# A change to a kernel

A Trainium2 kernel in raw Bass. Each change is traced through the code before it is run; then its result is given, and at the end why.

## The inputs

From the reference program:

~~~python
D_MODEL = 1024
BATCH = 1
SEQ = 512
DEPTH = 4
N_MIXERS = 3
N_A = (DEPTH + 2) // N_MIXERS
N_B = (DEPTH + 1) // N_MIXERS
N_C = DEPTH // N_MIXERS
DA_HEADS = 8
DA_HEAD_DIM = 64
DA_QK = 2 * DA_HEADS * DA_HEAD_DIM
DA_V = DA_HEADS * 2 * DA_HEAD_DIM
HG_EXPAND = 128
HG_HEADS = D_MODEL // HG_EXPAND
HG_KDIM = HG_EXPAND
HG_VDIM = D_MODEL // HG_HEADS
HG_FDIM = HG_HEADS * HG_KDIM
HG_CHUNK = 64
SW_Q_HEADS = 16
SW_KV_HEADS = 2
SW_HEAD_DIM = 64
SW_GROUP = SW_Q_HEADS // SW_KV_HEADS
SW_WINDOW = 128
SW_IN = SW_Q_HEADS * SW_HEAD_DIM + 2 * SW_KV_HEADS * SW_HEAD_DIM
N_BUCKETS = 32
MAX_DISTANCE = 128
N_BIAS_HEADS = 16
BLOCK = 128
D_FF = 4 * D_MODEL
PLE_DIM = 256
ALPHA = (2 * DEPTH) ** 0.25
BETA = (8 * DEPTH) ** -0.25
LN_EPS = 1e-5
RMS_EPS = 1e-6
DEPTH_2 = 1
CHUNK = 64
RET_HEADS = 4
RET_DK = 128
RET_DV = 256
RET_QK_WIDTH = RET_HEADS * RET_DK
RET_V_WIDTH = RET_HEADS * RET_DV
LRU_WIDTH = 1024
LRU_BLOCKS = 4
LRU_BLOCK = LRU_WIDTH // LRU_BLOCKS
LRU_CONV = 4
def setup_inputs(seed=0):
    out = dict(first_inputs(seed))
    for name, value in second_inputs(seed + 1).items():
        if name != "x":
            out[name + "_2"] = value
    return out
def setup_inputs(seed=0):
    import zlib
    import numpy as np
    out = dict(_drawn_inputs(seed))
    spreads = {}
    factors = {'hg_lower_bound': 8.0,
     'da_subln': 8.0,
     'hg_gnorm': 8.0,
     'sw_sinks': 8.0,
     'norm1_w_2': 3.611,
     'merge_gate_b_2': 8.0,
     'ret_gn_w_2': 22.941,
     'lru_conv_b_2': 9.074,
     'lru_b_r_2': 40.6,
     'lru_b_i_2': 27.887,
     'norm2_w_2': 12.755,
     'ffn_conv_b_2': 18.694,
     'norm_f_w_2': 8.097}
    for name, (base, spread) in spreads.items():
        noise = np.random.default_rng([zlib.crc32(name.encode()), seed]).standard_normal(out[name].shape)
        drawn = base * np.exp(spread * noise) if base else spread * noise
        out[name] = jnp.asarray(drawn.astype(out[name].dtype))
    for name, factor in factors.items():
        out[name] = (out[name] * factor).astype(out[name].dtype)
    return out
~~~

## The kernel

This version passes the check below. Parts that the changes do not touch are left out, as marked.

~~~python
import math
from contextlib import ExitStack
import numpy as np
import concourse.bass as bass
from concourse import mybir
F32 = mybir.dt.float32
F32R = mybir.dt.float32r
I32 = mybir.dt.int32
ALU = mybir.AluOpType
ACT = mybir.ActivationFunctionType
P = 128
S = 512
D = 1024
KT = D // P
# ... lines 15 to 27 left out
RING = 4
# ... lines 29 to 50 left out
    for layer in range(NL):
# ... lines 52 to 72 left out
    gate, both = (lambda n: w(6144 + n * 256)), (lambda n: ("lru_w_r_2", 0, -2, n))
# ... lines 74 to 82 left out
N_SLABS = len(PLAN.slabs)
# ... lines 84 to 92 left out
SLOT = [s for s, _ in SLOTS]
BEFORE = [b for _, b in SLOTS]
LANDED = [16 * (SLOT[:n + 1].count(SLOT[n]) - (SLOT[n] == 0)) for n in range(N_SLABS)]
# ... lines 96 to 103 left out
PIECES = [(0, 1), (1, 1), (2, 2), (4, 2), (6, 2)]
# ... lines 105 to 129 left out
        self.own, self.n, self.at, self.reg, self.per = own, {}, None, None, {}
    def sig(self, sem=None):
        sem = self.own if sem is None else sem
        self.n[sem.name] = self.n.get(sem.name, 0) + 1
        self.at = sem
        return sem, 1
# ... lines 136 to 150 left out
def build(nc, stream, xin, pin, pos, vecs, relb, onehot, eye, picks, decay, out):
    with ExitStack() as ctx:
# ... lines 153 to 159 left out
        raw, wlo, whi = [], [], []
# ... lines 161 to 170 left out
        gh = place("gh", [P, KT, S], F32R)
        gl = place("gl", [P, KT, S], F32R)
        vec = place("vec", [P, NVEC])
        ident = place("ident", [P, P])
        ones = place("ones", [P, P])
        pick = place("pick", [P, len(HG_LEVELS), P // 2], I32)
        small = place("small", [P, 256])
# ... lines 178 to 269 left out
        tab = a("tab", [33, 1280])
        rb = a("rb", [33, 16])
        tabo = a("tabo", [16, 1280])
# ... lines 273 to 276 left out
        proj = ctx.enter_context(nc.psum_tensor("proj", [P, 4, S], F32))
        mix = ctx.enter_context(nc.psum_tensor("mix", [P, 4, S], F32))
# ... lines 279 to 283 left out
        def sem(name):
            return ctx.enter_context(nc.semaphore(name))
        raw_in = [sem(f"raw_in{i}") for i in range(RING)]
        hi_done = sem("hi_done")
        split_done = sem("split_done")
        unit_done = sem("unit_done")
        rel = {"act": sem("banks_read_act"), "dve": sem("banks_read_dve")}
        xh_ready, xl_ready = sem("xh_ready"), sem("xl_ready")
        gh_ready, gl_ready = sem("gh_ready"), sem("gl_ready")
# ... lines 293 to 296 left out
        first_in = [sem(f"first_in{t}") for t in range(4)]
        first_hi, first_lo = sem("first_hi"), sem("first_lo")
        table_out, biased_sw = sem("table_out"), sem("biased_sw")
        biased = [sem(f"biased{i}") for i in range(HEADS)]
        m = {}
        def M(name):
# ... lines 303 to 309 stand in the diff
                     "rsc rmul rav r_turned r_centred bias_in0 bias_in1 sw_bias0 sw_bias1 hi_even "
                     "hg_av sw_scores sw_masked sw_negmax sw_expd sw_attn sw_transposed "
                     "sw_v_turned sw_v_copied sw_at_copied sw_av sw_out sw_hi sw_lo pos_in trig z_ret rvar rstdd tap tap2 gelu2 stored "
                     "six_lo weighted r_act u_act b_done hl_done z_lru mixed final_out lamsum lamexp lamprod").split():
            M(name)
        block = ctx.enter_context(nc.Block())
# ... lines 316 to 318 left out
        def _(sp):
            for t in range(4):
                sp.dma_start(raw[0][:, 2 * t:2 * t + 2].rearrange("p k n -> p (k n)"), stream[0, :, 512 * t:512 * t + 512]).then_inc(first_in[t], 16)
            for n in range(1, N_SLABS):
                if n < 3:
                    sp.wait_ge(x_in[n + 1], 16)
                elif n == 3:
                    sp.wait_ge(raw_in[2], 16)
                else:
                    sp.wait_ge(unit_done, PLAN.last_unit[BEFORE[n]] + 1)
                if n == RETURNED:
                    sp.wait_ge(gl_ready, 4 * (G_GEN["mixed"] + 1))
                if n == 2:
                    for dst, src in (vec[:, :], vecs), (ident[:, :], eye), (tab[:, :], onehot), (rb[0:32, :], relb):
# ... lines 333 to 335 left out
                sp.dma_start(raw[SLOT[n]][:, :, :].rearrange("p k n -> p (k n)"), stream[n]).then_inc(raw_in[SLOT[n]], 16)
            for hf in range(2):
                for t in range(KT // 2):
                    p2 = slice(2 * t, 2 * t + 2)
                    sp.wait_ge(M("final_out"), KT // 2 * hf + t + 1)
                    sp.dma_start(out[:, p2, cols(hf)], fin[:, p2, cols(hf)]).then_inc(M("stored"), 16)
            sp.wait_ge(M("stored"), KT * 16)
        @block.gpsimd
        def _(pool):
            def add_third(l, total, value, sem_):
                pool.wait_ge(sem_, 5 * l + 3)
                nc.gpsimd.tensor_tensor(total[:, :, cols(1)], total[:, :, cols(1)], value[:, :, cols(1)], ALU.add).then_inc(sem_, 1)
            def low_parts(l, hf, pieces):
                for p in pieces:
                    if l % 2 == 0 and hf == 0 and p == 2:
                        pool.wait_ge(rel["dve"], PLAN.released(NORM_UNITS[l] + 2)[1])
                        add_third(l, s1, h[:, 4:6, :], M("s1_added"))
                    if l % 2 == 0 and hf == 0 and p == 3:
                        pool.wait_ge(M("sq_done"), 6 * l + 5)
                        add_third(l, s2, sq[:, 0], M("s2_added"))
                    k, n = PIECES[p]
                    pool.wait_ge(M("ln_full"), 10 * l + 5 * hf + p + 1)
                    sem_ = M("half_x") if hf == 0 else xl_ready if p else M("low_even")
                    nc.gpsimd.tensor_tensor(xl[:, k:k + n, cols(hf)], h[:, k:k + n, cols(hf)], xh[:, k:k + n, cols(hf)].bitcast(F32), ALU.subtract)\
                        .then_inc(sem_, 1)
            def high_part(n):
                pool.wait_ge(raw_in[SLOT[n]], LANDED[n])
                nc.gpsimd.tensor_scalar(whi[SLOT[n]][:, :, :], raw[SLOT[n]][:, :, :], 1.0, 0.0, ALU.mult, ALU.add).then_inc(hi_done, 1)
            norm_at = {}
# ... lines 365 to 375 stand in the diff
                    if n == NORM_SLABS[l] + 6:
                        pool.wait_ge(M("s2_added"), 5 * l + 5)
                pool.wait_ge(split_done, n)
                if n == NORM_SLABS[9] + 7:
                    pool.wait_ge(xl_ready, 4 * (X_GEN["rms2"] + 1))
                high_part(n)
        @block.tensor
        def _(pe):
            def passes(out, wparts, xparts, first, last, check=False):
                (wh, wl), (ah, al) = wparts, xparts
                nc.tensor.matmul(out, wh, ah, start=first, stop=False, skip_group_check=check)
                nc.tensor.matmul(out, wh, al, start=False, stop=False, skip_group_check=check)
                return nc.tensor.matmul(out, wl, ah, start=False, stop=last, skip_group_check=check)
            def begin_unit(u):
                if u:
                    pe.wait_ge(split_done, PLAN.unit_slab[u] + 1)
# ... lines 392 to 394 left out
            def feature_chunk(u, k, kn, w0, operand):
                slot = SLOT[PLAN.unit_slab[u]]
                oh, ol = operand
                for j in range(2):
                    c = slice(j * P, (j + 1) * P)
                    last = passes(proj[:, 2 * (u % 2) + j, :], (whi[slot][:, w0 + k, c], wlo[slot][:, w0 + k, c]),
                                  (oh[:, k, :], ol[:, k, :]), k == 0, k == kn - 1)
                return last
            def token_chunk(u, k, kn, operand, c0=0, width=256, banks=(0, 1)):
# ... lines 404 to 406 left out
                for st in range(4):
                    o = proj[:, 2 * (u % 2) + banks[st // per], (st % per) * width:(st % per + 1) * width]
                    t = slice(st * P, (st + 1) * P)
                    w = slice(c0, c0 + width)
                    ah, al, wh, wl = oh[:, k, t], ol[:, k, t], whi[slot][:, k, w], wlo[slot][:, k, w]
                    nc.tensor.matmul(o, ah, wh, start=k == 0 and st % per == 0, stop=False, skip_group_check=True)
                    nc.tensor.matmul(o, ah, wl, start=False, stop=False, skip_group_check=True)
                    last = nc.tensor.matmul(o, al, wh, start=False, stop=k == kn - 1, skip_group_check=True)
                return last
            def operand_wait(which, gen, k):
                if k % 2 == 0:
                    hi, lo = (xh_ready, xl_ready) if which == "x" else (gh_ready, gl_ready)
                    pe.wait_ge(hi, gen * 4 + k // 2 + 1)
                    pe.wait_ge(lo, gen * 4 + k // 2 + 1)
            X, G = (xh, xl), (gh, gl)
            def whole_unit(u, which, gen=None, token=False, kn=8, w0=0, operand=None):
# ... lines 423 to 428 left out
                last.then_inc(unit_done, 1)
# ... lines 430 to 436 left out
            def out_chunks(layer, first, end):
                for i in range(first, end):
# ... lines 439 to 444 left out
                    if k == 7:
                        last.then_inc(unit_done, 1)
            def out_halves(layer, first, end):
                for j, k in HALVES[first:end]:
                    u = PLAN.at[f"out{layer}"][1] + j
                    if k == 0:
                        pe.wait_ge(split_done, PLAN.unit_slab[u] + 1)
                    out_operand(layer, k)
                    last = half_chunk(u, k, 0, X, True, mix[:, j - 2, :])
                    if k == 7:
                        last.then_inc(M("half_done"), 1)
            def stats(l, hf):
                for q, total, sem_ in ((0, s1, M("s1_added")), (1, s2, M("s2_added"))):
# ... lines 458 to 460 left out
                    for t in range(2 * hf, 2 * hf + 2):
                        for part in range(2):
                            at = (2 * q + t % 2) * P
                            last = nc.tensor.matmul(mix[:, 0, at:at + P], total[:, part, t * P:(t + 1) * P], ones[:, :],
                                                    start=part == 0, stop=part == 1, skip_group_check=True)
                last.then_inc(M("stats"), 1)
# ... lines 467 to 474 left out
            def half_chunk(u, k, hf, operand, own_banks, bank=None):
                slot = SLOT[PLAN.unit_slab[u]]
                oh, ol = operand
                for j in range(2):
                    c = slice(j * P, (j + 1) * P)
                    o = proj[:, 2 * (u % 2) + hf, cols(j)] if own_banks else proj[:, 2 * (u % 2) + j, cols(hf)]
                    if bank is not None:
                        o = bank[:, cols(j)]
                    wh, wl, ah, al = whi[slot][:, k, c], wlo[slot][:, k, c], oh[:, k, cols(hf)], ol[:, k, cols(hf)]
                    nc.tensor.matmul(o, wh, ah, start=k == 0 and (j if own_banks else hf) == 0, stop=False, skip_group_check=True)
                    nc.tensor.matmul(o, wh, al, start=False, stop=False, skip_group_check=True)
                    last = nc.tensor.matmul(o, wl, ah, start=False, stop=k == 7, skip_group_check=True)
                return last
            def pair(ua, which, gen, made=None, read=None, halves=0):
                ub = ua + 1
                points = {}
                if made is not None:
                    late = made == 8 or halves == 2
                    points[(ua, 1, 6 if late else 4)] = (stats, made, 0)
                    points[(ub, 1, 1) if late else (ua, 1, 7)] = (spread, made, 0)
                if read is not None:
                    points[(ub, 0, 1) if read >= 8 else (ua, 0, 6)] = (stats, read, 1)
                    points[(ub, 0, 3 if read >= 8 else 0)] = (spread, read, 1)
                for u, hf in ((ua, 0), (ub, 0), (ua, 1), (ub, 1))[halves:]:
# ... lines 499 to 510 left out
                            operand_wait(which, gen, k)
                        last = half_chunk(u, k, hf, X if which == "x" else G, made is not None)
                    if hf:
                        last.then_inc(unit_done, 1)
                    elif made is not None:
                        last.then_inc(M("half_done"), 1)
            def start():
                pe.wait_ge(loaded, 16 * LOADS)
                pe.wait_ge(M("start_dve"), 1)
                for j in range(4):
# ... lines 521 to 540 stand in the diff
                def scores(k):
                    it = 32 * d + k
                    g, hh, qb = k // 8, k // 4 % 2, k % 4
                    if k % 8 == 0:
                        e, v = PLAN.released(u0 + 3 * g + 1)
                        pe.wait_ge(rel[e], v)
                    if it:
                        pe.wait_ge(M("masked"), 2 * it)
                    for mp in range(2):
                        r = slice(64 * mp, 64 * mp + 64)
# ... lines 551 to 573 left out
                    for kb in range(qb + 1):
                        last = nc.tensor.matmul(mix[:, 3, qb * P:(qb + 1) * P], da_v[:, g % 2, kb, hh * P:(hh + 1) * P],
                                                da_at[:, k % 2, kb * P:(kb + 1) * P], start=kb == 0, stop=kb == qb)
                    last.then_inc(M("av"), 1)
                def mean_square(k):
                    n = post_base(layer) + k // 4
# ... lines 580 to 588 stand in the diff
                for k in range(32 + 4):
                    if k < 32:
                        scores(k)
                    if k == 32:
                        pe.wait_ge(M("masked"), 64 * (d + 1))
                    if k >= 32:
# ... lines 595 to 613 left out
            def hg_mixer(layer):
                s0, u0 = PLAN.at[f"mix{layer}"]
                gen = G_GEN[f"in{layer}"]
                def chunk(g, c):
# ... lines 618 to 624 left out
                    if k == 7:
                        last.then_inc(unit_done, 1)
                def same_place(g):
# ... lines 628 to 631 left out
                    for hh in range(2):
                        for t in range(4):
                            c = slice(t * P, (t + 1) * P)
# ... lines 635 to 701 left out
            def sw_mixer(layer):
# ... lines 703 to 705 left out
                def chunk(g, c):
# ... lines 707 to 710 left out
                    if c == 7:
                        last.then_inc(unit_done, 1)
                def scores(k):
# ... lines 714 to 721 left out
                    k0 = max(n - 1, 0) * P
# ... lines 723 to 779 left out
            def ffn(layer):
                s0, u0 = PLAN.at[f"ffn{layer}"]
                pair(u0, "x", X_GEN[f"ln1{layer}"], read=2 * layer)
                for q in range(4):
                    for j in range(0 if q else 2, 4):
                        whole_unit(u0 + 8 * q + j, "x", X_GEN[f"ln1{layer}"])
# ... lines 786 to 791 stand in the diff
                elif layer == 1:
                    hg_mixer(layer)
                else:
                    sw_mixer(layer)
                s0, u0 = PLAN.at[f"out{layer}"]
                if layer % 3:
# ... lines 798 to 803 left out
                for j in range(4):
                    whole_unit(u0 + j, "p", kn=2, w0=2 * j, operand=(ph, plo))
                    if j == 0:
                        stats(2 * layer + 1, 1)
# ... lines 808 to 813 left out
            def ret_mixer():
                s0, u0 = PLAN.at["ret"]
                gen = G_GEN["in4"]
                def chunks(first, end):
                    for c in range(first, end):
# ... lines 819 to 822 left out
                        if k == 7:
                            last.then_inc(unit_done, 1)
# ... lines 825 to 875 left out
            for n in range(4):
                whole_unit(u0 + 3 * n, "g")
                for t in range(2):
# ... lines 879 to 883 left out
                    last.then_inc(unit_done, 1)
# ... lines 885 to 900 left out
            stats(10, 1)
            spread(10, 1)
        @block.scalar
        def _(act):
# ... lines 905 to 908 left out
            def banks(u):
                return proj[:, 2 * (u % 2):2 * (u % 2) + 2, :]
            def done(u):
                act.wait_ge(unit_done, u + 1)
            for t in range(4):
                p2 = slice(2 * t, 2 * t + 2)
                act.dma_start(h[:, p2, :], xin[:, p2, :]).then_inc(x_in[t], 16)
            act.wait_ge(M("start_dve"), 1)
            A(small[:, 253:254], small[:, 252:253], ACT.Copy).then_inc(*own.sig())
            for t in range(4):
                p2 = slice(2 * t, 2 * t + 2)
                act.wait_ge(x_in[t], 16)
                A(gh[:, p2, :], h[:, p2, :], ACT.Copy).then_inc(*own.sig(gh_ready))
            act.wait_ge(M("start_pe"), 1)
            A(tabo[:, :].rearrange("p (a b) -> p a b", a=4), mix[0:16, :, 0:320], ACT.Copy, scale=-1.0).then_inc(*own.sig(M("start_act")))
            mine()
            act.dma_start(bass.AP(tensor=table_da.tensor, offset=0, ap=[[8 * Q, 16], [Q + 16, 8], [1, 640]]),
# ... lines 926 to 932 stand in the diff
            mine()
            A(small[:, 44:52], small[:, 44:52], ACT.Exp, scale=-1.0).then_inc(*own.sig(M("lamexp")))
            act.wait_ge(table_out, 32)
            for hd in range(HEADS):
                act.dma_start(bias_da[2 * hd:2 * hd + 2].rearrange("m (c p) j -> (m c) p j", c=8),
                              bass.AP(tensor=table_da.tensor, offset=127 + 2 * hd * 8 * Q, ap=[[Q, 16], [-1, 16], [1, S]]))\
                    .then_inc(biased[hd], 16)
            def squares(l, j, hf=None):
                u = NORM_UNITS[l] + j
                if l == 8:
                    act.wait_ge(M("h_gate"), {(0, None): 1, (1, None): 2, (2, 0): 3, (3, 0): 4, (2, 1): 5, (3, 1): 6}[j, hf])
                elif hf == 0:
                    act.wait_ge(M("h_half"), 2 * (l if l < 8 else l - 1) + j - 1)
                else:
                    act.wait_ge(rel["dve"], PLAN.released(u)[1])
                if j >= 2:
                    act.wait_ge(M("s2_added"), 5 * l + 1)
                A(sq[:, j % 2, :, cols(hf)], h[:, 2 * j:2 * j + 2, cols(hf)], ACT.Square).then_inc(*own.sig(M("sq_done")))
            def warm(func):
                A(small[:, 253:254], small[:, 252:253], func).then_inc(*own.sig())
            def std(l, hf):
                v = mix[:, 0, 2 * P + 1:3 * P + 2:P]
                act.wait_ge(M("var_done"), 2 * l + hf + 1)
                A(v, v, ACT.Sqrt).then_inc(*own.sig(M("std_done")))
            def ln_pieces(l, hf, pieces):
                for p in pieces:
                    k0, n = PIECES[p]
                    act.wait_ge(M("ln_u"), 10 * l + 5 * hf + p + 1)
                    for k in range(k0, k0 + n):
                        A(xh[:, k, cols(hf)], h[:, k, cols(hf)], ACT.Identity, scale=col("ln_g", 8 * l + k), bias=col("ln_b", 8 * l + k))\
                            .then_inc(*own.sig(xh_ready if hf and k % 2 else None))
                    for k in range(k0, k0 + n):
                        A(h[:, k, cols(hf)], h[:, k, cols(hf)], ACT.Identity, scale=col("ln_g", 8 * l + k), bias=col("ln_b", 8 * l + k))\
                            .then_inc(*own.sig(M("ln_full") if k == k0 + n - 1 else None))
            def rms_chunks(l, hf, name, out_hi, hi_sem, first=0, end=KT):
                for k in range(first, end):
                    act.wait_ge(M("ln_u"), 80 + 16 * (l - 8) + 8 * hf + k + 1)
                    sem_ = hi_sem if hf and k % 2 else M("r_hi")
                    A(out_hi[:, k, cols(hf)], tln[:, k % 4, :], ACT.Copy, scale=col(name, k)).then_inc(*own.sig(sem_))
# ... lines 972 to 976 left out
            def head_std(n, buf):
# ... lines 978 to 981 left out
                A(buf[:, :], mix[:, 2, :], ACT.Ln, scale=1.0 / P, bias=small[:, 252:253]).then_inc(*own.sig(M("o_std")))
                mine()
                A(buf[:, :], buf[:, :], ACT.Exp, scale=-0.5).then_inc(*own.sig(M("o_rstd")))
            def da_mixer(d, layer):
# ... lines 986 to 1021 left out
                def at_copy(k):
# ... lines 1023 to 1026 left out
                    A(da_at[:, k % 2, 0:(qb + 1) * P], mix[:, 2, 0:(qb + 1) * P], ACT.Copy).then_inc(*own.sig(M("at_copied")))
                def head_hi(hd):
                    n = post_base(layer) + hd
                    act.wait_ge(M("o_norm"), n + 1)
                    A(xh[:, hd, :], post_on[:, :], ACT.Copy, scale=small[:, 10 + d:11 + d]).then_inc(*own.sig(xh_ready if hd % 2 else M("hi_even")))
# ... lines 1032 to 1056 left out
            def hg_mixer(layer):
# ... lines 1058 to 1080 left out
                def mean_squares(g):
# ... lines 1082 to 1090 left out
                    A(small[:, 216:224], small[:, 216:224], ACT.Sqrt, scale=1.0 / P, bias=small[:, 252:253]).then_inc(*own.sig(M("hg_std")))
# ... lines 1092 to 1098 left out
                def head_hi(hd):
                    act.wait_ge(M("z_done"), hd + 1)
                    A(xh[:, hd, :], hg_z[:, hd % 2, :], ACT.Copy).then_inc(*own.sig(xh_ready if hd % 2 else M("hi_even")))
# ... lines 1102 to 1117 left out
            def sw_mixer(layer):
# ... lines 1119 to 1125 left out
                def evac(g):
# ... lines 1127 to 1129 left out
                    A(sw_q[:, g % 2], banks(u0 + 1 + g), ACT.Copy, scale=-0.125).then_inc(*own.sig(rel["act"]))
                def exps(k):
# ... lines 1132 to 1138 left out
                    A(small[:, 140 + 4 * b:144 + 4 * b], small[:, 140 + 4 * b:144 + 4 * b], ACT.Exp).then_inc(*own.sig(M("sw_expd")))
                def at_copy(q):
# ... lines 1141 to 1143 left out
                    A(sw_at[:, q % 2], mix[:, 2, :].rearrange("p (a b) -> p a b", a=4), ACT.Copy).then_inc(*own.sig(M("sw_at_copied")))
                def hi(k):
# ... lines 1146 to 1150 left out
                    A(sw_o[:, k % 2], mix[:, 3, 0:256].rearrange("p (a b) -> p a b", a=2), ACT.Copy).then_inc(*own.sig(M("sw_out")))
# ... lines 1152 to 1158 left out
                for c in range(2):
                    r = slice(64 * c, 64 * c + 64)
                    A(sw_k[r, c, :], kb[r, :], ACT.Copy).then_inc(*own.sig(M("kcopy")))
                A(sw_vt[:, :], proj[:, 2 * (u0 % 2) + 1, :], ACT.Copy).then_inc(*own.sig(rel["act"]))
# ... lines 1163 to 1167 left out
                A(sw_v[:, :, :].rearrange("p s n -> p (s n)"), mix[:, 2, :], ACT.Copy).then_inc(*own.sig(M("sw_v_copied")))
# ... lines 1169 to 1181 left out
            def ffn(layer):
                s0, u0 = PLAN.at[f"ffn{layer}"]
                for q in range(4):
# ... lines 1185 to 1190 left out
                    for j in range(4):
                        u = u0 + 8 * q + j
                        done(u)
                        A(rl[:, :, :], banks(u), ACT.Relu).then_inc(*own.sig(M("relu_done")))
                        act.wait_ge(rel["dve"], PLAN.released(u)[1])
                        A(gh[:, 2 * j:2 * j + 2, :], hid[:, :, :], ACT.Copy).then_inc(*own.sig(gh_ready))
            for layer in range(NL):
# ... lines 1198 to 1217 left out
                A(ph[:, :, :], pf[:, :, :], ACT.Copy).then_inc(*own.sig(M("p_hi")))
# ... lines 1219 to 1230 left out
                def ple(j):
                    done(u0 + j)
                    A(po[:, 2 * j:2 * j + 2, :], banks(u0 + j), ACT.Copy).then_inc(*own.sig(rel["act"]))
# ... lines 1234 to 1244 left out
                for j in range(4 if layer < NL - 1 else 2):
# ... lines 1246 to 1249 left out
                    p2 = slice(2 * j, 2 * j + 2)
                    if layer < NL - 1:
                        act.wait_ge(M("h_new"), layer * 4 + j + 1)
                        A(gh[:, p2, :], h[:, p2, :], ACT.Copy).then_inc(*own.sig(gh_ready))
                    else:
                        squares(8, j)
            def gate_half(j, hf):
                u = NORM_UNITS[8] + j
                if hf == 0:
                    act.wait_ge(M("half_done"), 16 + j - 1)
                    act.wait_ge(M("h_gate"), j - 1)
                else:
                    done(u)
                A(sg[:, j % 2, :, cols(hf)], proj[:, 2 * (u % 2) + hf, :].rearrange("p (j t) -> p j t", j=2), ACT.Sigmoid).then_inc(*own.sig(rel["act"] if hf else M("sg_half")))
# ... lines 1264 to 1278 left out
            act.wait_ge(gl_ready, 4 * (G_GEN["in4"] + 1))
            act.dma_start(rt_d[:, :, :], decay).then_inc(M("decay_in"), 16)
            def ret_in(n):
# ... lines 1282 to 1285 left out
                A(rt_f[:, :, :], banks(u), ACT.Copy, scale=P ** -0.5 if n % 2 else 1.0).then_inc(*own.sig(rel["act"]))
            def ret_value(g, hh):
                u = u0 + 2 + 6 * g + hh
                done(u)
                A(rt_v[g][:, hh].rearrange("p (b s) n -> p b (s n)", b=2), banks(u), ACT.Copy).then_inc(*own.sig(rel["act"]))
# ... lines 1291 to 1302 left out
            def ret_centre(hd):
# ... lines 1304 to 1309 left out
                for t in range(4):
                    A(rt_o[:, t, :], mix[:, 2 + t // 2, t % 2 * 256:t % 2 * 256 + 256], ACT.Identity,
                      scale=small[:, 192 + t:193 + t], bias=small[:, 196 + t:197 + t]).then_inc(*own.sig(M("r_centred") if t == 3 else None))
            def ret_hi(hd):
                act.wait_ge(M("z_ret"), hd + 1)
                A(xh[:, 2 * hd:2 * hd + 2, :], rt_z[:, :, :], ACT.Copy).then_inc(*own.sig(xh_ready))
# ... lines 1316 to 1340 left out
            for j in range(4):
# ... lines 1342 to 1347 left out
                A(xh[:, 2 * j:2 * j + 2, :], xc[:, 2 * j:2 * j + 2, :], ACT.Copy).then_inc(*own.sig(xh_ready))
            s0, u0 = PLAN.at["lru"]
            act.wait_ge(rel["dve"], PLAN.released(PLAN.at["reto"][1] + 3)[1])
            for n in range(4):
# ... lines 1352 to 1364 left out
                for t in range(2):
                    k = 2 * n + t
                    A(la[:, t, :], lr[:, t, :], ACT.Exp, scale=small[:, 36 + k:37 + k]).then_inc(*own.sig())
                    A(lu[:, t, :], lr[:, t, :], ACT.Tanh, scale=small[:, 28 + k:29 + k]).then_inc(*own.sig(M("u_act")))
# ... lines 1369 to 1371 left out
            for j in range(4):
# ... lines 1373 to 1379 left out
                A(xh[:, 2 * j:2 * j + 2, :], lr[:, :, :], ACT.Copy).then_inc(*own.sig(xh_ready))
            for j in range(4):
                act.wait_ge(M("mixed"), j + 1)
                A(gh[:, 2 * j:2 * j + 2, :], mixt[:, 2 * j:2 * j + 2, :], ACT.Copy).then_inc(*own.sig(gh_ready))
# ... lines 1384 to 1397 left out
            for q in range(3):
                for j in range(4):
                    u = u0 + 12 * q + 2 * j
                    done(u)
                    act.wait_ge(gl_ready, 4 * (G_GEN["ffnb"] + q) + j)
                    for t in range(2):
                        k = 8 * q + 2 * j + t
                        A(cv[:, t, :], banks(u)[:, t, :], ACT.Identity, scale=col("fconvw", 48 + k), bias=col("fconvb", k)).then_inc(*own.sig(M("tap2")))
# ... lines 1406 to 1408 left out
                    A(gh[:, 2 * j:2 * j + 2, :], hid2[:, :, :], ACT.Copy).then_inc(*own.sig(gh_ready))
            def weighted(first, end, hf):
                for k in range(first, end):
                    A(fin[:, k, cols(hf)], h[:, k, cols(hf)], ACT.Copy, scale=col("normf", k)).then_inc(*own.sig(M("weighted") if k == end - 1 else None))
# ... lines 1413 to 1426 left out
        def _(dve):
# ... lines 1428 to 1431 left out
            def banks(u):
                return proj[:, 2 * (u % 2):2 * (u % 2) + 2, :]
            def done(u):
                dve.wait_ge(unit_done, u + 1)
            lo_next = [0]
            def low_parts(slab):
                while lo_next[0] <= min(slab, N_SLABS - 1):
                    n = lo_next[0]
                    dve.wait_ge(hi_done, n + 1)
                    V.tensor_tensor(wlo[SLOT[n]][:, :, :], raw[SLOT[n]][:, :, :], whi[SLOT[n]][:, :, :].bitcast(F32), ALU.subtract).then_inc(*own.sig(split_done))
                    lo_next[0] += 1
# ... lines 1443 to 1449 stand in the diff
            V.memset(rb[32:33, :], 1.0).then_inc(*own.sig(M("start_dve")))
            for t in range(4):
# ... lines 1452 to 1459 stand in the diff
            V.tensor_tensor(small[0:64, 0:4], lam[:, :, 0], lam[:, :, 1], ALU.mult).then_inc(*own.sig(M("lamprod")))
            lb = lambda j: col("lb", 8 * j, 8)
            mxl = small[:, 52:60]
            V.tensor_tensor(mxl, lb(0), lb(1), ALU.max).then_inc(*own.sig())
            for j in (2, 3):
# ... lines 1465 to 1471 left out
            dve.wait_ge(M("lamexp"), 1)
# ... lines 1473 to 1478 left out
            dve.wait_ge(M("lamexp"), 2)
            ex = lambda j: small[:, 64 + 8 * j:72 + 8 * j]
            V.tensor_tensor(mxl, ex(0), ex(1), ALU.add).then_inc(*own.sig())
            for j in (2, 3):
                mine()
                V.tensor_tensor(mxl, mxl, ex(j), ALU.add).then_inc(*own.sig())
# ... lines 1485 to 1489 left out
            V.tensor_scalar(small[:, 20:28], small[:, 12:20], -1.0, 1.0, ALU.mult, ALU.add).then_inc(*own.sig())
            dve.wait_ge(M("lamexp"), 3)
            e_, s_, s2_, p_ = small[:, 44:52], small[:, 52:60], small[:, 160:168], small[:, 168:176]
            V.tensor_scalar(s_, e_, 2.0, None, ALU.add).then_inc(*own.sig())
# ... lines 1494 to 1501 left out
            for c in (13, 11, 9, 7, 5, 3):
                mine()
                V.scalar_tensor_tensor(p_, p_, 1.0 / c, s2_, ALU.add, ALU.mult).then_inc(*own.sig())
            mine()
            V.scalar_tensor_tensor(p_, p_, 1.0, s_, ALU.add, ALU.mult).then_inc(*own.sig())
# ... lines 1507 to 1509 left out
            V.scalar_tensor_tensor(small[:, 28:36], p_, 16.0, e_, ALU.mult, ALU.add).then_inc(*own.sig())
# ... lines 1511 to 1524 left out
            def sums(l, j, hf=None):
# ... lines 1526 to 1528 left out
                for total, first, value, sem_ in pairs:
                    if total is s2:
                        dve.wait_ge(M("sq_done"), 6 * l + SQ_AT[j, hf])
# ... lines 1532 to 1534 left out
                    V.tensor_tensor(total[:, :, cols(hf)], first if j == 1 else total[:, :, cols(hf)], value, ALU.add).then_inc(*own.sig(sem_))
# ... lines 1536 to 1538 left out
            def norm_variance(l, hf):
# ... lines 1540 to 1542 left out
                dve.wait_ge(M("stats"), 2 * l + hf + 1)
                if l < 2 * NL:
# ... lines 1545 to 1548 left out
                    V.scalar_tensor_tensor(v, squared, 1.0 / D, q, ALU.mult, ALU.add).then_inc(*own.sig())
                    mine()
                    V.tensor_scalar(v, v, 0.0, LN_EPS, ALU.max, ALU.add).then_inc(*own.sig(M("var_done")))
                else:
                    V.tensor_scalar(v, squared, 1.0 / D, RMS_EPS, ALU.mult, ALU.add).then_inc(*own.sig(M("var_done")))
# ... lines 1554 to 1590 left out
            def border(l, scaled, apply):
                u, base = NORM_UNITS[l], NORM_SLABS[l]
                filled_tail = l in (0, 6)
                def half(j, hf):
                    if hf:
                        done(u + j)
                    else:
                        dve.wait_ge(M("half_done"), 2 * l + j - 1)
# ... lines 1599 to 1649 left out
            def da_mixer(d, layer):
                s0, u0 = PLAN.at[f"mix{layer}"]
                def mask(k):
# ... lines 1653 to 1658 left out
                    for mp in range(2):
                        c = 100 + 2 * (k % 2) + mp
                        V.tensor_tensor_reduce(out=da_s[:, k % 2, mp, 0:w], in0=mix[:, mp, 0:w], in1=da_b[:, hd % 2, mp, S - w:S],
                                               scale=1.0, scalar=3.0e38, op0=ALU.add, op1=ALU.min, accum_out=small[:, c:c + 1])\
# ... lines 1663 to 1671 left out
                def combine(k):
# ... lines 1673 to 1678 left out
                    V.scalar_tensor_tensor(da_a[:, k % 2, 0:w], da_s[:, k % 2, 0, 0:w], small[:, 176 + c:177 + c], da_t[:, k % 2, 0:w],
                                           ALU.mult, ALU.add).then_inc(*own.sig(M("attn")))
# ... lines 1681 to 1703 left out
            def hg_mixer(layer):
                s0, u0 = PLAN.at[f"mix{layer}"]
                def forget(g):
                    dve.wait_ge(rel["act"], PLAN.released(u0 + 4 * g)[1])
                    mine()
                    for t in range(2):
                        c = 2 * g + t
                        V.tensor_scalar(hg_f[:, t, :], hg_f[:, t, :], small[:, 20 + c:21 + c], small[:, 12 + c:13 + c], ALU.mult, ALU.add).then_inc(*own.sig())
                    mine()
                    V.tensor_scalar(hg_k[:, g % 2], hg_f[:, :, :], -1.0, 1.0, ALU.mult, ALU.add).then_inc(*own.sig(M("hg_keys")))
# ... lines 1714 to 1793 left out
            def sw_mixer(layer):
                s0, u0 = PLAN.at[f"mix{layer}"]
                xg = X_GEN[f"mix{layer}"]
                def mask(k):
# ... lines 1798 to 1814 left out
                    V.tensor_tensor(es, sink, nm, ALU.add).then_inc(*own.sig(M("sw_negmax")))
                def normal(k):
# ... lines 1817 to 1822 left out
                    V.tensor_tensor(r, ss, es, ALU.add).then_inc(*own.sig())
# ... lines 1824 to 1847 left out
            def ffn(layer):
                s0, u0 = PLAN.at[f"ffn{layer}"]
                r0, g0 = 16 * layer, 4 * G_GEN[f"ffn{layer}"]
                def angles(dst, quarter_turn):
# ... lines 1852 to 1861 left out
                    V.tensor_scalar(turn[:, :], ang[:, :], 1.0 / (2 * math.pi), quarter_turn, ALU.mult, ALU.add).then_inc(*own.sig())
                    mine()
                    V.tensor_scalar(turn[:, :], turn[:, :], MAGIC, None, ALU.add).then_inc(*own.sig())
# ... lines 1865 to 1867 left out
                    for c in (C1, C2, C3):
                        mine()
                        V.scalar_tensor_tensor(dst[:, :], turn[:, :], -c, src[:, :], ALU.mult, ALU.add).then_inc(*own.sig())
# ... lines 1871 to 1895 left out
            for layer in range(NL):
# ... lines 1897 to 1905 left out
                for j in range(4 if layer < NL - 1 else 2):
                    p2 = slice(2 * j, 2 * j + 2)
# ... lines 1908 to 1917 left out
            def gate_half(j, hf):
                p2 = slice(2 * j, 2 * j + 2)
# ... lines 1920 to 1927 left out
                V.tensor_tensor(h[:, p2, cols(hf)], h[:, p2, cols(hf)], g, ALU.add).then_inc(*own.sig(M("h_gate")))
# ... lines 1929 to 2016 left out
            for j in range(4):
# ... lines 2018 to 2025 left out
                p2 = slice(2 * j, 2 * j + 2)
                low_part(xl[:, p2, :], xc[:, p2, :], xh[:, p2, :], xl_ready, xh_ready, 4 * X_GEN["conv"] + j + 1)
            s0, u0 = PLAN.at["lru"]
            for n in range(4):
                p2 = slice(2 * n, 2 * n + 2)
# ... lines 2031 to 2046 left out
            for j in range(4):
                p2 = slice(2 * j, 2 * j + 2)
# ... lines 2049 to 2054 left out
            for j in range(4):
                p2 = slice(2 * j, 2 * j + 2)
# ... lines 2057 to 2168 left out
    for i, (name, j, k0, c0) in enumerate(PLAN.slabs):
# ... lines 2170 to 2202 left out
~~~

## The check

Each version is built for the chip and then run in the instruction-level simulator with its race detector on. The run must end, and the outputs must be finite and agree with the reference within bounds. A version can fail by a data race, a semaphore race, a deadlock, NaN or inf, wrong values, a read of memory that it has not written, or a refusal by the build. The simulator fills memory that was never written with NaN and refuses most reads of bytes that still belong to an earlier tile. The race detector takes semaphore waits and drains, with what follows from them, as order. Queue order serves between TensorE's matmuls and transposes, except in the row-tile case below; on another engine it does not order a compute instruction's write after an earlier compute instruction's read, whatever the distance. It also counts as data races, when nothing orders them, two engines on one PSUM bank and 32-partition quadrant, reads included; two matmuls from different row tiles of one tiling mode into one bank and quadrant; and two Pool instructions in which different Q7 cores both read or both write the same 16 partitions, the cores being counted from each operand's start partition. A wait on an engine's compute instruction covers its earlier compute instructions. Most reads of SBUF or PSUM bytes last written under another tensor's name are refused, padding included.

## Change 1, to the kernel above

~~~diff
--- before.py
+++ after.py
@@ -303,7 +303,7 @@
             if name not in m:
                 m[name] = sem(name)
             return m[name]
-        for name in ("start_pe start_act start_dve relu_done half_done h_half h_gate sg_half s1_added sq_done s2_added stats var_done "
+        for name in ("start_pe start_act start_dve ones_set relu_done half_done h_half h_gate sg_half s1_added sq_done s2_added stats var_done "
                      "std_done norm_ready spread ln_u ln_full low_even half_x half_r r_hi p_in p_hi p_lo h_new scores masked negmax expd coef second "
                      "attn transposed at_copied av o_sq o_ms o_std o_rstd o_norm z_done "
                      "hg_prod hg_sc hg_pick hg_far_copied hg_keys hg_std hg_rstd hg_normed hg_turned kdup kcopy rot_in rot_done decay_in "
@@ -365,11 +365,12 @@
             for l in range(2 * NL):
                 norm_at.setdefault(NORM_SLABS[l] + 6, []).append((l, 0, (0, 1, 2, 3, 4)))
                 norm_at.setdefault(NORM_SLABS[l] + 7 - l % 2, []).append((l, 1, (0, 1, 2, 3, 4)))
-            for t in range(4):
-                p2 = slice(2 * t, 2 * t + 2)
-                pool.wait_ge(first_in[t], 16)
-                nc.gpsimd.tensor_scalar(whi[0][:, p2], raw[0][:, p2], 1.0, 0.0, ALU.mult, ALU.add).then_inc(first_hi if t < 3 else hi_done, 1)
-            for n in range(1, N_SLABS):
+            for n in range(2):
+                for t in range(4):
+                    p2 = slice(2 * t, 2 * t + 2)
+                    pool.wait_ge(*((raw_in[1], LANDED[1]) if n else (first_in[t], 16)))
+                    nc.gpsimd.tensor_scalar(whi[n][:, p2], raw[n][:, p2], 1.0, 0.0, ALU.mult, ALU.add).then_inc(first_hi if t < 3 else hi_done, 1)
+            for n in range(2, N_SLABS):
                 for at in norm_at.get(n, ()):
                     low_parts(*at)
                 for l in (8, 9):
@@ -521,20 +522,33 @@
                     last = nc.tensor.matmul(mix[0:16, j, 0:320], rb[:, :], tab[:, j * 320:(j + 1) * 320], start=True, stop=True)
                 last.then_inc(M("start_pe"), 1)
                 pe.wait_ge(M("lamprod"), 1)
-                pe.wait_ge(M("start_act"), 1)
-                nc.tensor.matmul(mix[:, 0, 0:4], ones[0:64, :], small[0:64, 0:4], start=True, stop=True).then_inc(M("lamsum"), 1)
+                nc.tensor.matmul(mix[:, 0, 400:404], ones[0:64, :], small[0:64, 0:4], start=True, stop=True).then_inc(M("lamsum"), 1)
+            def first_chunks(k0):
+                t = k0 // 2 + 1
+                passes_ = ((whi[0], gh, ((gh_ready, t), (first_hi, t) if t < 4 else (hi_done, 1))),
+                           (whi[0], gl, ((gl_ready, t),)),
+                           (wlo[0], gh, ((first_lo, t) if t < 4 else (split_done, 1),)))
+                for i, (w_, x_, needs) in enumerate(passes_):
+                    for need in needs:
+                        pe.wait_ge(*need)
+                    for k in (k0, k0 + 1):
+                        for j in range(2):
+                            last = nc.tensor.matmul(proj[:, j, :], w_[:, k, j * P:(j + 1) * P], x_[:, k, :], start=k == 0 and i == 0,
+                                                    stop=k == 7 and i == 2, skip_group_check=True)
+                if k0 == 6:
+                    last.then_inc(unit_done, 1)
             def da_mixer(d, layer):
                 s0, u0 = PLAN.at[f"mix{layer}"]
                 gen = G_GEN[f"in{layer}"]
                 def chunk(g, c):
                     u = u0 + 3 * g + c // 8
                     k = c % 8
-                    if k == 0:
+                    if k == 0 and u > 1:
                         begin_unit(u)
                     if g == 0 and c < 8:
                         operand_wait("g", gen, k)
-                        if layer == 0 and k % 2 == 0:
-                            pe.wait_ge(*((first_lo, k // 2 + 1) if k < 6 else (split_done, 1)))
+                    if layer == 0 and g == 0 and c < 16 and k % 2 == 0:
+                        pe.wait_ge(*((first_lo, k // 2 + 4) if k < 6 else (split_done, 2)))
                     last = token_chunk(u, k, 8, G) if c // 8 == 2 else feature_chunk(u, k, 8, 0, G)
                     if k == 7:
                         last.then_inc(unit_done, 1)
@@ -580,9 +594,12 @@
                     pe.wait_ge(M("o_sq"), n + 1)
                     pe.wait_ge(M("at_copied"), 32 * d + min(k + 2, 32))
                     nc.tensor.matmul(mix[:, 2, :], ones[:, :], post_sq[:, :], start=True, stop=True).then_inc(M("o_ms"), 1)
-                for c in range(24):
+                if layer == 0:
+                    for k in (0, 2, 4, 6):
+                        first_chunks(k)
+                for c in range(0 if layer else 8, 24):
                     chunk(0, c)
-                    if layer == 0 and c == 7:
+                    if layer == 0 and c == 11:
                         start()
                 if layer == 0:
                     pe.wait_ge(M("lamexp"), 1)
@@ -786,6 +803,9 @@
                     for j in range(4 if q < 3 else 2):
                         whole_unit(u0 + 8 * q + 4 + j, "g", G_GEN[f"ffn{layer}"] + q)
                 pair(u0 + 30, "g", G_GEN[f"ffn{layer}"] + 3, made=2 * layer + 1)
+            pe.wait_ge(M("ones_set"), 1)
+            for i in range(22):
+                nc.tensor.matmul(mix[:, 3, 0:P], ones[:, :], ones[:, :], start=True, stop=True)
             for layer in range(NL):
                 if layer % 3 == 0:
                     da_mixer(layer // 3, layer)
@@ -926,7 +946,7 @@
                           tabo[:, 0:640].rearrange("m (a b) -> m a b", a=1).broadcast_to([16, 8, 640])).then_inc(table_out, 16)
             act.dma_start(table, tabo[:, :]).then_inc(table_out, 16)
             act.wait_ge(M("lamsum"), 1)
-            A(small[:, 4:8], mix[:, 0, 0:4], ACT.Exp).then_inc(*own.sig(M("lamexp")))
+            A(small[:, 4:8], mix[:, 0, 400:404], ACT.Exp).then_inc(*own.sig(M("lamexp")))
             act.wait_ge(M("start_dve"), 2)
             A(small[:, 64:96], small[:, 64:96], ACT.Exp).then_inc(*own.sig(M("lamexp")))
             A(small[:, 44:52], col("lamb", 0, 8), ACT.Abs).then_inc(*own.sig())
@@ -1443,7 +1463,7 @@
             def low_part(lo, full, hi, sem, hi_sem, hi_value):
                 dve.wait_ge(hi_sem, hi_value)
                 V.tensor_tensor(lo, full, hi.bitcast(F32), ALU.subtract).then_inc(*own.sig(sem))
-            V.memset(ones[:, :], 1.0).then_inc(*own.sig())
+            V.memset(ones[:, :], 1.0).then_inc(*own.sig(M("ones_set")))
             V.memset(small[:, :], 0.0).then_inc(*own.sig())
             mine()
             V.memset(small[:, 252:253], RMS_EPS).then_inc(*own.sig())
@@ -1452,8 +1472,10 @@
                 p2 = slice(2 * t, 2 * t + 2)
                 low_part(gl[:, p2, :], h[:, p2, :], gh[:, p2, :], gl_ready, gh_ready, t + 1)
                 low_part(wlo[0][:, p2], raw[0][:, p2], whi[0][:, p2], first_lo if t < 3 else split_done, *((first_hi, t + 1) if t < 3 else (hi_done, 1)))
-            lo_next[0] = 1
-            low_parts(1)
+            for t in range(4):
+                p2 = slice(2 * t, 2 * t + 2)
+                low_part(wlo[1][:, p2], raw[1][:, p2], whi[1][:, p2], first_lo if t < 3 else split_done, *((first_hi, t + 4) if t < 3 else (hi_done, 2)))
+            lo_next[0] = 2
             dve.wait_ge(loaded, 16 * LOADS)
             mine()
             lam = col("lam", 0, 8)[0:64, :].rearrange("p (a b) -> p a b", b=2)
~~~

### Trace

1. The diff, hunk by hunk.
 - Semaphore `ones_set` is added.
 - Pool: slabs 0 and 1 are both made in four pieces (`whi[n]`, `raw[n]`, `first_hi`, `hi_done`). The general loop starts at 2.
 - PE `start()`: the wait on `start_act` goes, and the lambda sum moves from `mix[:, 0, 0:4]` to `mix[:, 0, 400:404]`.
 - PE `first_chunks`: unit 0 runs pass by pass into `proj` banks 0 and 1.
 - PE `chunk`: `begin_unit` is skipped for unit 1, and the piece waits move to `first_lo` 4 to 6 and `split_done` 2.
 - PE loop: layer 0 starts at chunk 8, and `start()` comes after chunk 11.
 - PE warm-up: 22 matmuls of `ones` into `mix[:, 3, 0:P]`.
 - ACT: the lambda Exp reads columns 400 to 403.
 - DVE: the `ones` memset signals `ones_set`, and `wlo[1]` is made in four pieces.

2. Pool pieces. For n = 0, piece t waits `(first_in[t], 16)` and the counts reach `first_hi` 1, 2, 3 and `hi_done` 1. For n = 1 each piece waits `(raw_in[1], LANDED[1])`. If `SLOT[1]` is 1, which unprinted lines decide, `LANDED[1]` is 16 * (1 - 0) = 16. SP issues that load as `raw_in[SLOT[n]], 16`, so one load meets it. `first_hi` then goes to 4, 5, 6 and `hi_done` to 2. All increments of each semaphore come from Pool. Does the lost `pool.wait_ge(split_done, 1)` matter for n = 1? It preceded a first write to `whi[1]`, which has no earlier reader in the printed code. The loop at n = 2 still waits `split_done` 2. Closed.

3. DVE pieces. `wlo[0]` takes `first_hi` 1, 2, 3 and `hi_done` 1. `wlo[1]` takes `first_hi` t + 4 = 4, 5, 6 and then `hi_done` 2. Its signals are `first_lo` 4, 5, 6 and `split_done` 2. `lo_next[0] = 2` then makes the next general piece wait `hi_done` 3 and raise `split_done` to 3, so the numbering agrees with `split_done, n` in Pool.

4. `first_chunks`, trip k0 = 0: t = 1. Pass 0 waits `gh_ready` 1 and `first_hi` 1, pass 1 waits `gl_ready` 1, pass 2 waits `first_lo` 1. Trip k0 = 4 uses 3 for each. Trip k0 = 6 uses `gh_ready` 4, `hi_done` 1, `gl_ready` 4 and `split_done` 1. Each wait covers k0 and k0 + 1, which are piece p2 = 2(t - 1), 2(t - 1) + 1.
 Does the start flag clear a neighbour's sum? `start=k == 0 and i == 0` occurs once for j = 0 in bank 0 and once for j = 1 in bank 1. The Trainium skill's PSUM page confines the clear to one bank and the quadrants written. The last matmul has k = 7, i = 2, j = 1 and raises `unit_done` once. Operands keep the dtypes of `passes`. Closed.

5. Unit 1, chunks 8 to 15: with u0 = 0, u = 1 and `begin_unit` is skipped. At k = 0, 2, 4 the waits are `first_lo` 4, 5, 6; at k = 6 it is `split_done` 2. Low parts follow high parts on DVE, so `whi[1]` is covered too. `gh` and `gl` were waited to 4 in step 4. Banks 2 and 3 of `proj` have no earlier user printed. Chunk 16 gives u = 2 and calls `begin_unit(2)`. In layer 3 the unit number exceeds 1 and the loop starts at 0, so nothing is skipped there.

6. Could the later `start()` close a cycle? Chunks 8 to 11 need `first_lo` 4 and 5, which come from DVE before its `dve.wait_ge(loaded, 16 * LOADS)`. ACT makes `gh` before `act.wait_ge(M("start_pe"), 1)`. SP issues slab 1 after `x_in[2]` and the constants after `x_in[3]`, with no wait on PE. No cycle appears in the printed lines.

7. Warm-up. `pe.wait_ge(M("ones_set"), 1)` is met by the memset's own increment, so `ones` is written before the first read. The output is 128 fp32 columns of bank 3. Its neighbours on PE are `start()`'s matmuls in bank 3, columns 0 to 319, with `start=True`; TensorE queue order serves, and they overwrite columns 0 to 127. ACT first reads `mix` after `start_pe`, which comes later on PE. Closed.

8. The lambda sum. Lines after the change: `last.then_inc(M("start_pe"), 1)`, `pe.wait_ge(M("lamprod"), 1)`, then the matmul into `mix[:, 0, 400:404]`. On ACT: `act.wait_ge(M("start_pe"), 1)`, then the Copy of `mix[0:16, :, 0:320]` into `tabo`, raising `start_act`.
 Bytes: the Copy reads bank 0 bytes 0 to 1279 on partitions 0 to 15; the matmul writes bytes 1600 to 1615 of bank 0 on partitions 0 to 127. The bytes are disjoint, yet bank 0, quadrant 0 is common to both. Does moving the columns make the pair legal? The check counts two engines on one bank and quadrant, reads included, and the PSUM page of the Trainium skill says a different address in the same bank and quadrant still collides.

9. Is there another order between the Copy and that matmul? PE's only wait between them is `lamprod`. DVE raises it after its low pieces, `dve.wait_ge(loaded, 16 * LOADS)` and `mine()`. The low pieces wait on `gh_ready`, `first_hi` and `hi_done`. On ACT the `gh_ready` copies precede the tabo Copy, so they do not cover it. Pool's increments rest on DMA only. SP's constants load rests on `x_in`. None of these follows `start_act`. In the other direction, ACT waits `start_pe`, which is raised before the lambda matmul. So neither access is ordered before the other; the removed `pe.wait_ge(M("start_act"), 1)` was the edge.

10. The remaining places. The Exp at columns 400 to 403 waits `lamsum` and reads what the matmul wrote. The `start=True` clear touches bits in bank 0 only, and the table values stay. `small[0:64, 0:4]` is written under `lamprod`. Values would stay right; the fault is the ordering alone.

11. Forecast: the piecewise loading, unit 0 and the warm-up are covered by their waits. The unordered pair of ACT's `tabo` Copy and PE's lambda matmul in `mix` bank 0, quadrant 0 exists on every schedule, since no wait joins them. It is met in the start phase, before any output. A data race by PSUM bank conflict is expected.

Verdict before the run: it fails with a data race (chance of passing: 4 in 100).

### Result

The version failed with a data race.

~~~text
PsumBankConflict: PSUM bank conflict (core 0): Activation READ(mix) and the earlier PE WRITE(mix) both use PSUM bank 4, partitions 0-31, and nothing orders them: the earlier instruction is PE instruction #99 and engine Activation is only synchronized with PE instructions through #98.
Prior Instruction I-1928 :  PE Matmult wait:S[lamprod]>=1 out=[dt.float32@mix_set+400:[[2048, 128], [1, 4]]] in=[dt.float32@small_67_set:[[256, 64], [1, 4]], dt.float32@ones_65_set:[[128, 64], [1, 128]]] start_tensor_calc=True stop_tensor_calc=True tile_size=(64, 128) tile_position=(0, 0)  update:S[lamsum]++1
Current Instruction I-22742 : ACT Activation wait:S[start_pe]>=1 out=[dt.float32@tabo_140_set:[[1280, 16], [1, 1280]]] in=[dt.float32@mix_set:[[2048, 16], [512, 4], [1, 320]], 0, -1, 0] func=ActivationFunctionType.Copy  update:S[start_act]++1
~~~

## Trying a fix

Steps 8 and 9 found this fault: I-1928 is the lambda matmul into `mix[:, 0, 400:404]`, I-22742 the `tabo` Copy, and they meet in PSUM bank 4, partitions 0-31. The Copy reads all four `mix` banks, so the repair restores the `start_act` wait.

~~~diff
--- before.py
+++ after.py
@@ -523,4 +523,5 @@
                 last.then_inc(M("start_pe"), 1)
                 pe.wait_ge(M("lamprod"), 1)
+                pe.wait_ge(M("start_act"), 1)
                 nc.tensor.matmul(mix[:, 0, 400:404], ones[0:64, :], small[0:64, 0:4], start=True, stop=True).then_inc(M("lamsum"), 1)
             def first_chunks(k0):
~~~

The Copy raises `start_act` on completion, so PE writes bank 0 only after the read. No cycle follows: ACT needs only `start_pe` for the Copy, and PE raises that before the wait. Piecewise loading, unit 0, the warm-up and columns 400 to 403 stay. The remaining risk is a second fault that the first one hid, mainly in the left-out lines for bank release and unit numbering; the printed waits show none. Chance of passing: 90 in 100.

The patched version passed the check.

The pass confirms that the restored `start_act` wait cures the fault in the simulator; the patched version was not run on a chip. It gives up one part of the change: PE can no longer run the lambda sum, or chunk 12 behind it, before the Copy ends. The other hunks were not tested alone.

## Why change 1 failed

Two engines on one PSUM bank and 32-partition quadrant need an order between them even at disjoint columns. The rule is in the check's text and on the PSUM page of the Trainium skill. Before the change, PE's wait on `start_act` in `start()` supplied that order. That page reports such collisions on trn2 with an error status and wrong reads, so a chip would be exposed if the two overlap in time.

The trace in hindsight. Steps 8 and 9 decided it, and the message confirms both. Step 10 goes too far for a chip with "Values would stay right": by the same page, a colliding read mostly returns wrong data, although the bytes are disjoint. In step 7, "they overwrite columns 0 to 127" holds on partitions 0 to 15 alone, which are all that the Copy reads. Steps 2 and 5 rested on left-out lines, for `SLOT[1]` and for u0 = 0. The patched version keeps the pieces, unit 1 and the warm-up, and its pass settles those doubts in the simulator for the version as a whole. The trace named no second fault, and the patched version's run showed none.

To carry over. When a wait between two engines is dropped because an operand moved to other columns, check that it also left the PSUM bank and 32-partition quadrant that the other engine reads or writes, or that something else still orders the two, since disjoint columns do not separate them.
